# A change to a kernel

A Trainium2 kernel in raw Bass. Each change is traced through the code before it is run; then its result is given, and at the end why.

## The inputs

From the reference program:

~~~python
D_MODEL = 1024
BATCH = 1
SEQ = 1024
DEPTH = 1
DEC_BATCH = 8
DEC_SEQ = 4
PAST_LEN = 1024
PAGE_SIZE = 128
HEAD_DIM = 64
NSA_HEADS = 8
FOX_HEADS = 8
MIX_WIDTH = (NSA_HEADS + FOX_HEADS) * HEAD_DIM
NSA_KV_HEADS = 2
NSA_GROUP = NSA_HEADS // NSA_KV_HEADS
CMP_BLOCK = 32
CMP_STRIDE = 16
CMP_HIDDEN = 2 * HEAD_DIM
SLC_BLOCK = 64
N_SELECT = 16
WINDOW = 512
T5_BUCKETS = 32
T5_EXACT = T5_BUCKETS // 2
T5_MAX_DIST = 128
D_FF = -(-8 * D_MODEL // (3 * 256)) * 256
Q_BLOCK = 128
NORM_EPS = 1e-6
NEG_INF = -1e30
FORCE_SCORE = 1e4
FORGET_BIAS_INIT = 3.0
IN_SIZES = (NSA_HEADS * HEAD_DIM,) + (NSA_KV_HEADS * HEAD_DIM,) * 6 + (3 * NSA_HEADS,) + (FOX_HEADS * HEAD_DIM,) * 3 + (FOX_HEADS,)
IN_COLS = sum(IN_SIZES)
kernel_name = 'nsa_fox_hybrid_step'
_drawn_inputs = setup_inputs
def setup_inputs(seed: int = 0) -> dict:
    key = jax.random.key(seed)
    ks = jax.random.split(key, 32)
    def nrm(k, shape, scale=1.0):
        return scale * jax.random.normal(k, shape, jnp.float32)
    def gain(k, shape):
        return 1.0 + nrm(k, shape, 0.05)
    n_pages = PAST_LEN // PAGE_SIZE
    n_pool = (5 * DEC_BATCH * n_pages) // 4
    n_win = min(WINDOW, PAST_LEN)
    page_table = jax.random.permutation(ks[6], n_pool)[: DEC_BATCH * n_pages].reshape(DEC_BATCH, n_pages).astype(jnp.int32)
    return {
        'x_prompt': nrm(ks[0], (BATCH, SEQ, D_MODEL)),
        'x_sample': nrm(ks[1], (DEC_BATCH, DEC_SEQ, D_MODEL)),
        'cache_nsa_kv': nrm(ks[2], (DEPTH, n_pool, PAGE_SIZE, 4, NSA_KV_HEADS, HEAD_DIM)),
        'cache_fox_kv': nrm(ks[3], (DEPTH, n_pool, PAGE_SIZE, 2, FOX_HEADS, HEAD_DIM)),
        'cache_fox_logf': jax.nn.log_sigmoid(FORGET_BIAS_INIT + nrm(ks[4], (DEPTH, n_pool, PAGE_SIZE, FOX_HEADS))),
        'state_win_kv': nrm(ks[5], (DEPTH, DEC_BATCH, n_win, 2, NSA_KV_HEADS, HEAD_DIM)),
        'page_table': page_table,
        'rel_bias': nrm(ks[7], (T5_BUCKETS, NSA_HEADS), 0.5),
        'norm_mix_pre': gain(ks[8], (DEPTH, D_MODEL)),
        'norm_mix_post': gain(ks[9], (DEPTH, D_MODEL)),
        'norm_ffn_pre': gain(ks[10], (DEPTH, D_MODEL)),
        'norm_ffn_post': gain(ks[11], (DEPTH, D_MODEL)),
        'w_in': nrm(ks[12], (DEPTH, D_MODEL, IN_COLS), D_MODEL ** -0.5),
        'b_gate': nrm(ks[13], (DEPTH, 3, NSA_HEADS), 0.1),
        'b_forget': FORGET_BIAS_INIT + nrm(ks[14], (DEPTH, FOX_HEADS), 0.5),
        'cmp_pe': nrm(ks[15], (DEPTH, 2, CMP_BLOCK, HEAD_DIM), 0.1),
        'cmp_w1': nrm(ks[16], (DEPTH, 2, CMP_BLOCK * HEAD_DIM, CMP_HIDDEN), (CMP_BLOCK * HEAD_DIM) ** -0.5),
        'cmp_w2': nrm(ks[17], (DEPTH, 2, CMP_HIDDEN, HEAD_DIM), CMP_HIDDEN ** -0.5),
        'grp_norm_nsa': gain(ks[18], (DEPTH, NSA_HEADS * HEAD_DIM)),
        'grp_norm_fox': gain(ks[19], (DEPTH, FOX_HEADS * HEAD_DIM)),
        'w_o': nrm(ks[20], (DEPTH, MIX_WIDTH, D_MODEL), MIX_WIDTH ** -0.5),
        'w_ffn_gate': nrm(ks[21], (DEPTH, D_MODEL, D_FF), D_MODEL ** -0.5),
        'w_ffn_up': nrm(ks[22], (DEPTH, D_MODEL, D_FF), D_MODEL ** -0.5),
        'w_ffn_down': nrm(ks[23], (DEPTH, D_FF, D_MODEL), D_FF ** -0.5),
    }
def setup_inputs(seed=0):
    import zlib
    import numpy as np
    out = dict(_drawn_inputs(seed))
    spreads = {}
    factors = {}
    for name, (base, spread) in spreads.items():
        noise = np.random.default_rng([zlib.crc32(name.encode()), seed]).standard_normal(out[name].shape)
        drawn = base * np.exp(spread * noise) if base else spread * noise
        out[name] = jnp.asarray(drawn.astype(out[name].dtype))
    for name, factor in factors.items():
        out[name] = (out[name] * factor).astype(out[name].dtype)
    return out
~~~

## The kernel

This version passes the check below. Parts that the changes do not touch are left out, as marked.

~~~python
import numpy as np
import concourse.bass as bass
from concourse import mybir
from contextlib import ExitStack
F32 = mybir.dt.float32
F32R = mybir.dt.float32r
I32 = mybir.dt.int32
ACT = mybir.ActivationFunctionType
ALU = mybir.AluOpType
AX = mybir.AxisListType
P = 128
D = 1024
KD = D // P
T = 1024
QT = T // P
NS, TS = 8, 4
S = NS * TS
N = T + S
NB = N // 3
DH = 64
H = 8
# ... lines 22 to 24 left out
PAGES = PAST // PAGE
# ... lines 26 to 28 left out
CB, CS = 32, 16
# ... lines 30 to 36 left out
class Steps:
    def __init__(self, sem, names, rounds=1):
        self.sem, self.names, self.per = sem, list(names), len(names)
        self.index = {n: i for i, n in enumerate(self.names)}
        assert len(self.index) == self.per, "two steps of one name"
        self.slack = self.per if rounds > 1 else 0
        self.cursor = 0
    def start(self, eng):
        if self.slack:
            eng.sem_inc(self.sem, self.slack)
    def at(self, name, i=0, back=0):
        return i * self.per + (self.index[name] + 1 + self.slack - back * self.per)
    def wait(self, eng, name, i=0, back=0):
        if back and not self.slack:
            return
        eng.wait_ge(self.sem, self.at(name, i, back))
# ... lines 53 to 55 left out
        instruction.then_inc(self.sem, 1)
def apart(eng):
# ... lines 58 to 65 stand in the diff
        l.update(n0=n, t0=t, stored0=list(stored))
        n += 2 * l["pairs"]
        if l["turn"]:
            t += 2 * l["pairs"]
            per = [32, 48] if l["name"] == "win_kv" else [32, 32]
            l["per"] = per
            stored = [a + b * l["pairs"] for a, b in zip(stored, per)]
    return loops, n, t, stored
PLAN, NZ, NTURN, NAT_STORED = projection_plan()
TILE = {l["name"]: l["n0"] for l in PLAN}
KEY_TILES = [TILE["nsa_kv"] + 2, TILE["win_kv"]] + [TILE["fox_kv"] + k for k in range(H // 2)]
def program(nc, a, o, c):
# ... lines 78 to 80 left out
    with root:
        def sb(ctx, name, shape, dt=F32):
            return ctx.enter_context(nc.sbuf_tensor(name, shape, dt))
        def sem(name):
            return root.enter_context(nc.semaphore(name))
        psum = root.enter_context(nc.psum_tensor("psum", [P, 8, 512], F32))
        bank = [psum[:, i, :] for i in range(8)]
        zT = nc.dram_tensor("zT", (NZ, P, N), F32).ap()
        vw_nat = nc.dram_tensor("vw_nat", (T, P), F32).ap()
        negck = nc.dram_tensor("negck", (H, T), F32).ap()
        gfT = nc.dram_tensor("gfT", (GF, N), F32).ap()
        bias_tab = nc.dram_tensor("bias_tab", (H, P, 384), F32).ap()
        gates_dram = nc.dram_tensor("gates_dram", (3, NS, H * TS), F32).ap()
        kc_dram = nc.dram_tensor("kc_dram", (G * DH, NC), F32).ap()
        vc_dram = nc.dram_tensor("vc_dram", (NC, G * DH), F32).ap()
        x1_dram = nc.dram_tensor("x1_dram", (N, D), F32).ap()
        h_dram = nc.dram_tensor("h_dram", (FT, P, N), F32).ap()
        oT_dram = nc.dram_tensor("oT_dram", (2 * H * DH, N), F32).ap()
# ... lines 99 to 104 left out
        pages = sb(root, "pages", [1, NS * PAGES], I32)
        with ExitStack() as early:
            w1, chunks = early_tiles(nc, early)
# ... lines 108 to 127 left out
        w2_loaded, cleared = sem("b_w2_loaded"), sem("b_cleared")
        setup_loaded, new_loaded = sem("b_setup_loaded"), sem("b_new_loaded")
# ... lines 130 to 132 left out
        fox_loaded = [sem(f"c_fox_loaded{hp}") for hp in range(2)]
        shared_loaded = [sem(f"c_shared_loaded{n}") for n in range(2)]
# ... lines 135 to 143 stand in the diff
                ffn_out = sb(later, "ffn_out", [P, KD, N])
                x1 = sb(later, "x1", [P, QT, D])
# ... lines 146 to 149 left out
            w_o = [low[name][:, 0, e, :] for name in ("q_fox", "k_fox", "decay") for e in range(2)]
            w_o += [low["v_fox"][:, 0].rearrange("p t e d -> p (t e d)"), query_rows[:, 4 * T:5 * T]]
# ... lines 152 to 156 left out
def product(nc, dst, w_hi, w_lo, x_hi, x_lo, start, stop, onto=False):
    nc.tensor.matmul(dst, w_hi, x_hi, start=start, stop=False, skip_group_check=onto)
    nc.tensor.matmul(dst, w_hi, x_lo, start=False, stop=False, skip_group_check=onto)
# ... lines 160 to 165 stand in the diff
    return w1, ctx.enter_context(nc.sbuf_tensor("chunks", [P, 2, 2, PAGES, 2 * P], F32))
AHEAD = 46200
def ahead_tiles(nc, ctx):
    def sb(name, shape):
        return ctx.enter_context(nc.sbuf_tensor(name, shape, F32))
    sb("behind_ahead", [P, AHEAD])
    return dict(lf_rows=sb("lf_rows", [P, RN, PAGES, SEQ4, H]), q_nsa=sb("sq_nsa", [P, NS, 32]), q_fox=sb("sq_fox", [P, NS, 160]),
                k_new=sb("k_new", [P, 6, S]), lf_new=sb("lf_new", [32, RN, TS]), gates=sb("gates", [P, RN, 3]), iota=sb("iota", [P, 16]),
                bias_s=sb("bias_s", [P, P + TS]), mask_new=sb("mask_new", [P, TS + 2 * NEW]), overlap=sb("overlap", [NC, 16]),
                group_sum=sb("group_sum", [P, P]), neg_pick=sb("neg_pick", [32, SEQ4, 32]), w2k=sb("w2k", [P, 3 * DH]), w2v=sb("w2v", [P, DH]),
                pe_rows=sb("pe_rows", [CB, 2, G, DH]), ahead_end=sb("ahead_end", [P, 8]), bias_vec=sb("bias_vec", [H, 384]),
                rel=sb("rel", [33, H]), rel_rows=sb("rel_rows", [33, TS, P]), onehot=sb("onehot", [33, 384]))
def key_part_tiles(nc, ctx):
    ctx.enter_context(nc.sbuf_tensor("behind_key_parts", [P, AHEAD + 3240 + 384], F32))
    return [ctx.enter_context(nc.sbuf_tensor(name, [P, T], F32R)) for name in ("key_high", "key_low")]
def page_of(eng, pages, s, p):
    return eng.value_load(pages[0:1, s * PAGES + p:s * PAGES + p + 1], min_val=0, max_val=POOL_PAGES - 1)
def load_sequence(eng, a, pages, chunks, s, done):
    for p in range(PAGES):
        src = a["cache_nsa_kv"][0, bass.ds(page_of(eng, pages, s, p), 1)].rearrange("o p a g d -> (o p) (a g d)")[:, 0:2 * P]
        eng.dma_start(chunks[:, s // 2 % 2, s % 2, p, :], src).then_inc(done, 16)
def build_a(nc, a, o, c, env):
    (y_prompt, y_sample, nsa_kv_prompt, fox_kv_prompt, logf_prompt, win_kv_prompt,
     nsa_kv_sample, fox_kv_sample, logf_sample, win_kv_sample) = o
    ident, ones, gains, gf_nat, bank = (env[k] for k in ("ident", "ones", "gains", "gf_nat", "bank"))
    eps, pages, w1, chunks = (env[k] for k in ("eps", "pages", "w1", "chunks"))
    pages_loaded, w1_loaded, chunk_loaded = (env[k] for k in ("pages_loaded", "w1_loaded", "chunk_loaded"))
    zT, vw_nat, negck, gfT = (env[k] for k in ("zT", "vw_nat", "negck", "gfT"))
    lf_loaded, w2_loaded, cleared, setup_loaded, new_loaded = (env[k] for k in ("lf_loaded", "w2_loaded", "cleared", "setup_loaded", "new_loaded"))
    lf_rows, q_nsa, q_fox, k_new, lf_new, gates_s, bias_s = (env["ahead"][k] for k in ("lf_rows", "q_nsa", "q_fox", "k_new", "lf_new", "gates", "bias_s"))
    w2k, w2v, pe_rows, rel, rel_rows, onehot, bias_vec = (env["ahead"][k] for k in ("w2k", "w2v", "pe_rows", "rel", "rel_rows", "onehot", "bias_vec"))
    bias_tab, gates_dram = env["bias_tab"], env["gates_dram"]
    sem = env["sem"]
    ctx = ExitStack()
    with ctx:
        def sb(name, shape, dt=F32):
            return ctx.enter_context(nc.sbuf_tensor(name, shape, dt))
# ... lines 203 to 209 left out
        neg_cum = sb("neg_cum", [H, T])
        diag = sb("diag", [P, QT + 1, P])
        sb("x_rest", [P, (QT + 1) * D - 3 * N - T - (QT + 1) * P])
        with ExitStack() as first:
            w_gf = first.enter_context(nc.sbuf_tensor("w_gf", [P, KD, GF], F32))
            w_gf_hi = first.enter_context(nc.sbuf_tensor("w_gf_hi", [P, KD, GF], F32R))
            w_gf_lo = first.enter_context(nc.sbuf_tensor("w_gf_lo", [P, KD, GF], F32R))
        z_stage = sb("z_stage", [P, 2, N])
        with ExitStack() as first:
            square = first.enter_context(nc.sbuf_tensor("square", [P, D], F32))
# ... lines 220 to 224 left out
        w_ring = sb("w_ring", [P, 2, KD, P])
        w_hi = sb("w_hi", [P, 2, KD, P], F32R)
        w_lo = sb("w_lo", [P, 2, KD, P], F32R)
        gf_bias = sb("gf_bias", [GF, 1])
        key_high, key_low = env["key_high"], env["key_low"]
        key_high_set, key_low_set, key_stored = sem("key_high_set"), sem("key_low_set"), sem("key_stored")
        key_parts = env["key_parts"]
        x_loaded = [sem(f"x_loaded{t}") for t in range(QT + 1)]
        mix_gain_loaded, const_loaded, ident_loaded = sem("mix_gain_loaded"), sem("const_loaded"), sem("ident_loaded")
        w_gf_loaded, gf_loaded = sem("w_gf_loaded"), sem("gf_loaded")
        ones_set = sem("ones_set")
# ... lines 236 to 241 left out
        rel_loaded, gates_stored, tab_stored = sem("rel_loaded"), sem("gates_stored"), sem("tab_stored")
        w_loaded = [sem(f"w_loaded{s}") for s in range(2)]
# ... lines 244 to 258 stand in the diff
                for p in range(half * PAGES // 2, (half + 1) * PAGES // 2):
                    for q in range(SEQ4):
                        page = page_of(sp, pages, r * SEQ4 + q, p)
# ... lines 262 to 266 left out
            sp.dma_start(pages[:, :], a["page_table"].rearrange("s (p o) -> o (s p)", o=1)).then_inc(pages_loaded, 16)
            for s in range(2):
                sp.sem_inc(zt_stored[s], 16)
                sp.sem_inc(nat_stored[s], 16)
            sp.wait_ge(head_act, GF_ACT + 4)
            sp.wait_ge(head_dve, GF_DVE + 8)
            sp.dma_start(gfT[:, :], gfz[:, :]).then_inc(gf_stored, 16)
            sp.dma_start(negck[:, :], neg_cum[:, :]).then_inc(gf_stored, 16)
            for l in PLAN:
                def pair(i):
                    for s in range(2):
                        n = i * 2 + (l["n0"] + s)
                        sp.wait_ge(z_copied, n + 3)
                        sp.dma_start(zT[bass.ds(n, 1)].rearrange("o p n -> p (o n)"), z_stage[:, s, :]).then_inc(zt_stored[s], 16)
                    if not l["turn"]:
                        return
                    for s in range(2):
                        m = i * 2 + (l["t0"] + s)
                        sp.wait_ge(turn_copied, m * 3 + 5)
                        done = nat_stored[s]
                        if l["name"] == "win_kv":
# ... lines 288 to 290 left out
                            sp.dma_start(win_kv_sample[0, :, WIN - TS:WIN, kv].rearrange("s t g d -> s t (g d)"),
# ... lines 292 to 294 left out
                        else:
                            op, os = (nsa_kv_prompt, nsa_kv_sample) if l["name"] == "nsa_kv" else (fox_kv_prompt, fox_kv_sample)
# ... lines 297 to 301 left out
                loop(sp, l["pairs"], pair)
                if l is PLAN[0]:
                    sp.wait_ge(head_dve, GF_COPIED + 2)
                    with nc.allow_non_contiguous_dma(reason="eight numbers per token"):
                        sp.dma_start(logf_prompt[0, 0].rearrange("(t p) h -> p t h", p=P), gf_nat[:, 0:QT, 0:H]).then_inc(gf_stored, 16)
                        sp.dma_start(logf_sample[0].rearrange("s t h -> (s t) h"), gf_nat[0:S, QT, 0:H]).then_inc(gf_stored, 16)
# ... lines 308 to 316 stand in the diff
            pool.memset(w_gf[:, :, :], 0.0).then_inc(ones_set, 1)
            pool.memset(gf_bias[:, :], 0.0).then_inc(ones_set, 1)
# ... lines 319 to 321 left out
            with nc.allow_non_contiguous_dma(reason="gains are one number per row"):
                pool.dma_start(gains[:, 0, :], a["norm_mix_pre"][0].rearrange("(k p) -> p k", p=P)).then_inc(mix_gain_loaded, 16)
                pool.wait_ge(ones_set, 5)
                pool.dma_start(w_gf[:, :, 0:H], W[:, :, 2840:2848]).then_inc(w_gf_loaded, 16)
# ... lines 326 to 328 left out
            with nc.allow_non_contiguous_dma(reason="gains are one number per row"):
# ... lines 330 to 333 left out
                pool.dma_start(gf_bias[0:H, :], a["b_forget"][0].rearrange("(h o) -> h o", o=1)).then_inc(gf_loaded, 16)
                pool.dma_start(gf_bias[GATE0:GATE0 + 24, :], a["b_gate"][0].rearrange("b (h o) -> (b h) o", o=1)).then_inc(gf_loaded, 16)
            pool.memset(rel[32:33, :], NEG).then_inc(cleared, 1)
            pool.wait_ge(cleared, 1)
            pool.memset(rel_rows[:, :, :], 0.0).then_inc(cleared, 1)
            pool.memset(q_nsa[:, :, :], 0.0).then_inc(cleared, 1)
            pool.memset(q_fox[:, :, :], 0.0).then_inc(cleared, 1)
            pool.memset(w2k[:, :], 0.0).then_inc(cleared, 1)
            def spread_bias():
                pool.wait_ge(cleared, 5)
                pool.wait_ge(rel_loaded, 32)
                for t in range(TS):
                    nc.gpsimd.tensor_copy(rel_rows[:, t, :].rearrange("p (q h t) -> p q h t", q=SEQ4, t=TS)[:, :, :, t],
                                          rel[:, :].unsqueeze(1).to_broadcast([33, SEQ4, H])).then_inc(cleared, 1)
            def load_sampled():
                with nc.allow_non_contiguous_dma(reason="gates, heads and forget logs of the sampled tokens"):
                    pool.wait_ge(gf_stored, 64)
                    for br in range(3):
                        pool.dma_start(gates_dram[br].rearrange("s (h t) -> h s t", t=TS),
                                       gfT[GATE0 + br * H:GATE0 + (br + 1) * H, T:N].rearrange("h (s t) -> h s t", t=TS)).then_inc(gates_stored, 16)
                    pool.wait_ge(head_dve, TAB_COPIED + 1)
                    pool.dma_start(bias_tab, bias_vec[:, :].unsqueeze(1).to_broadcast([H, P, 384])).then_inc(tab_stored, 16)
# ... lines 356 to 362 left out
                    for s in range(NS):
                        pool.dma_start(lf_new[s % SEQ4 * H:(s % SEQ4 + 1) * H, s // SEQ4, :], gfT[0:H, T + s * TS:T + (s + 1) * TS]).then_inc(new_loaded, 16)
# ... lines 365 to 369 left out
                    for s in range(2):
                        pool.wait_ge(zt_stored[s], stored)
                    pool.wait_ge(cleared, 5)
                    for h in range(H):
# ... lines 374 to 381 stand in the diff
                if l is PLAN[0]:
                    spread_bias()
                def pair(i):
                    for s in range(2):
                        n = i * 2 + (l["n0"] + s)
                        pool.wait_ge(w_split, n + 1)
                        pool.dma_start(w_ring[:, s], W[:, :, bass.ds(i * 256 + (l["col"] + s * P), P)]).then_inc(w_loaded[s], 16)
                loop(pool, l["pairs"], pair)
                if l is PLAN[0]:
                    pool.dma_start(win_kv_sample[0, :, 0:WIN - TS].rearrange("s w a g d -> s w (a g d)"),
                                   a["state_win_kv"][0, :, TS:WIN].rearrange("s w a g d -> s w (a g d)")).then_inc(win_moved, 16)
# ... lines 393 to 395 left out
        @block.tensor
# ... lines 397 to 496 left out
        def _(act):
# ... lines 498 to 526 left out
            act.wait_ge(head_dve, GF_DVE + 5)
            nc.scalar.activation(lf_abs[:, :], lf_abs[:, :], ACT.Exp, scale=-1.0).then_inc(head_act, 1)
            act.wait_ge(head_act, GF_ACT + 3)
# ... lines 530 to 543 stand in the diff
                    j = KEY_TILES.index(n)
                    act.wait_ge(z_copied, n + 3)
                    act.wait_ge(head_pe, TAB_DONE + 1)
                    if j:
                        act.wait_ge(key_stored, 64 * j)
                    nc.scalar.copy(key_high[:, :], z_stage[:, s, 0:T]).then_inc(key_high_set, 1)
                    act.wait_ge(key_high_set, j + 1)
                    for g in range(2):
                        act.dma_start(key_parts[j, g, 0:DH], key_high[g * DH:(g + 1) * DH, :].bitcast(F32)).then_inc(key_stored, 16)
                    act.wait_ge(key_low_set, j + 1)
                    for g in range(2):
                        act.dma_start(key_parts[j, g, DH:2 * DH], key_low[g * DH:(g + 1) * DH, :].bitcast(F32)).then_inc(key_stored, 16)
                def pair(i, keys=()):
                    for s in range(2):
# ... lines 558 to 560 left out
                        act.wait_ge(nat_stored[s], i * l["per"][s] + l["stored0"][s])
                        for part in range(3):
                            act.wait_ge(turned, m * 3 + (part + 1))
                            src = bank[6 + (part if s == 0 else 1 - part) % 2]
                            if part < 2:
                                nc.scalar.copy(nat[:, s, 4 * part:4 * part + 4, :],
                                               src[:, :].rearrange("p (q n) -> p q n", q=4)).then_inc(turn_copied, 1)
                            else:
                                nc.scalar.copy(nat[0:S, s, QT, :], src[0:S, 0:P]).then_inc(turn_copied, 1)
                        if s == 1 and s in keys:
# ... lines 571 to 576 stand in the diff
            by_k = gains[:, 0, :].unsqueeze(2)
            dve.sem_inc(w_split, 2)
# ... lines 579 to 605 left out
            dve.sem_inc(z_copied, 1)
# ... lines 607 to 610 left out
            nc.vector.tensor_copy(bias_vec[:, :], bank[7][0:H, 0:384]).then_inc(head_dve, 1)
            nc.vector.tensor_copy(bias_s[:, :], bank[6][:, 0:P + TS]).then_inc(head_dve, 1)
# ... lines 613 to 627 left out
            def forget_logs():
# ... lines 629 to 634 left out
                nc.vector.tensor_tensor(gfz[0:H, :], lf_min[:, :], lf_abs[:, :], ALU.subtract).then_inc(head_dve, 1)
                dve.wait_ge(head_dve, GF_DVE + 6)
                dve.wait_ge(ones_set, 5)
                nc.vector.tensor_tensor_scan(neg_cum[:, :], ones[0:H, 0:1].to_broadcast([H, T]), gfz[0:H, 0:T], 0.0, ALU.mult, ALU.subtract).then_inc(head_dve, 2)
            for l in PLAN:
                scale = SCALE if l["name"] in ("q_n", "q_f") else 1.0
                def take(i, s, ahead=True):
                    n = i * 2 + (l["n0"] + s)
                    dve.wait_ge(z_done, n + 3)
                    dve.wait_ge(zt_stored[s], i * 16 + 16 * (l["n0"] // 2 + 1))
# ... lines 645 to 648 left out
                    last.then_inc(z_copied, 1)
                    if ahead:
                        split(n + 2, s, i * 16 + 16 * (l["n0"] // 2 + 2))
                def key_low_of(n, s):
                    j = KEY_TILES.index(n)
                    dve.wait_ge(key_high_set, j + 1)
                    nc.vector.tensor_tensor(key_low[:, :], z_stage[:, s, 0:T], key_high[:, :].bitcast(F32), ALU.subtract).then_inc(key_low_set, 1)
# ... lines 656 to 668 left out
                    take(1, 1)
                else:
# ... lines 671 to 677 stand in the diff
        return
    with eng.Fori(0, count) as i:
        body(i)
SEQ4 = 4
RN = NS // SEQ4
NEW = SEQ4 * TS
L = PAST + TS
# ... lines 685 to 696 left out
        for c, (of, _, n) in enumerate(CT_TILES):
# ... lines 698 to 721 left out
B_JOBS = compress_jobs() + [job for r in range(RN) for job in key_jobs(r) + value_jobs(r)]
# ... lines 723 to 725 left out
        self.engine = {name: engine for name, engine, _ in jobs}
        self.bank, self.before = {}, {}
        for ring, banks in self.RINGS.items():
# ... lines 729 to 802 left out
def build_b(nc, a, o, c, env):
    (y_prompt, y_sample, nsa_kv_prompt, fox_kv_prompt, logf_prompt, win_kv_prompt,
     nsa_kv_sample, fox_kv_sample, logf_sample, win_kv_sample) = o
# ... lines 806 to 811 stand in the diff
    bias_s, mask_new, overlap, group_sum, neg_pick, w2k, w2v, pe_rows = (
        env["ahead"][k] for k in ("bias_s", "mask_new", "overlap", "group_sum", "neg_pick", "w2k", "w2v", "pe_rows"))
    ctx = ExitStack()
    with ctx:
        def sb(name, shape, dt=F32, where=None):
            return (where or ctx).enter_context(nc.sbuf_tensor(name, shape, dt))
        with ExitStack() as early:
            sb("early_space", [P, EARLY], where=early)
            chunksT = sb("chunksT", [P, 2, CS, 5, DH], where=early)
# ... lines 821 to 843 left out
        v_new = sb("v_new", [NEW, RN, 2 * P + 512])
# ... lines 845 to 850 left out
        B = Banks(B_JOBS)
# ... lines 852 to 869 left out
        block = env["block"]
        @block.sync
        def _(sp):
# ... lines 873 to 927 left out
            load_fox_queries(sp, env, 0, slice(0, T // 2), env["fox_rest_loaded"])
            load_bias(sp, env, slice(2, H), env["bias_rest_loaded"])
            load_shared_keys(sp, env, 1)
        @block.gpsimd
        def _(pool):
            ids = {}
            def read_four(r):
                ids.clear()
                for p in range(PAGES):
                    for q in range(SEQ4):
                        ids[p, q] = page_of(pool, pages, r * SEQ4 + q, p)
            def load_nsa(r):
                if r:
                    PE.wait(pool, ("o_nsa", r - 1))
                for q in range(SEQ4):
                    pool.dma_start(win_rows[:, :, q, :], a["state_win_kv"][0, r * SEQ4 + q].rearrange("(t p) a g d -> p t (a g d)", p=P)).then_inc(win_loaded, 16)
# ... lines 944 to 954 stand in the diff
                for q in range(SEQ4):
                    pool.dma_start(v_new[q * TS:(q + 1) * TS, r, P:2 * P],
                                   win_kv_sample[0, r * SEQ4 + q, WIN - TS:WIN, 1].rearrange("t g d -> t (g d)")).then_inc(v_new_loaded, 16)
                pool.dma_start(v_new[:, r, 2 * P:2 * P + 512], fox_kv_sample[0, four, :, 1].rearrange("s t h d -> (s t) (h d)")).then_inc(v_new_loaded, 16)
# ... lines 959 to 964 left out
            for r in range(RN):
                with nc.allow_non_contiguous_dma(reason="four tokens of four sequences per head"):
                    DVE.wait(pool, ("ev", ("ot_nsa", r)))
                    for g in range(G):
                        for q in range(SEQ4):
                            pool.dma_start(by_head[:, g * R:(g + 1) * R, T + r * 16 + q * TS:T + r * 16 + (q + 1) * TS],
                                           o_nsaT[g * DH:(g + 1) * DH, q * 32 + g * R * TS:q * 32 + (g + 1) * R * TS].rearrange("p (h t) -> p h t", t=TS)).then_inc(nsa_out_stored, 16)
# ... lines 972 to 977 left out
        @block.tensor
        def _(pe):
            def bank_of(job):
# ... lines 981 to 986 stand in the diff
            def rows_of(q):
# ... lines 988 to 993 stand in the diff
            def compress(st):
                tiles = [(t, count) for t, (of, _, count) in enumerate(CT_TILES) if of == st]
                for t, count in tiles:
                    pe.wait_ge(chunk_loaded[t % 2], CT_LOADED[t])
                    for kv in range(2):
                        for half in range(2 * count):
                            job = ("ct", t, kv, half)
                            dst = bank_of(job)
                            for k in range(4):
                                last = nc.tensor.transpose(dst[:, k * P:(k + 1) * P], chunks[:, t % 2, half // 2, half % 2 * 4 + k, kv * P:(kv + 1) * P], ident[:, :])
# ... lines 1004 to 1006 left out
                if st == 0:
                    pe.wait_ge(cleared, CLEARED + 1)
# ... lines 1009 to 1220 left out
        def evict_ct(eng, copy, steps, job):
# ... lines 1222 to 1224 left out
            if st:
                PE.wait(eng, ("hid", 0, 1, 1))
            steps.done(copy(chunksT[:, kv, :, first + half // 2, half % 2 * 32:half % 2 * 32 + 32].rearrange("p j c -> p c j"),
                            psum[:, B.bank[job], :].rearrange("p (c j) -> p c j", j=CS)), ("ev", job))
        def evict_keys(eng, copy, steps, job):
            kind, r, n = job[:3]
            PE.wait(eng, job)
            if kind == "kf":
                slot = (n * SEQ4 + job[3]) % 12
                if n >= 3:
                    PE.wait(eng, ("use_f", r, n - 3))
                elif r:
                    PE.wait(eng, ("use_f", r - 1, 7))
                dst = kT_fox[:, slot, :]
            elif kind == "kw":
                if n == 3:
                    PE.wait(eng, ("use_w", r, 0))
                elif r:
                    PE.wait(eng, ("use_s", r - 1, 7))
                dst = kT_nsa[:, n % 3, :]
            else:
                PE.wait(eng, ("use_s", r, n - 3) if n >= 3 else ("use_w", r, n + 1))
                dst = kT_nsa[:, (n + 1) % 3, :]
            steps.done(copy(dst, psum[:, B.bank[job], :]), ("ev", job))
        @block.scalar
        def _(act):
            def turn_done(job):
                _, r, _ = job
                PE.wait(act, job)
                src = psum[:, B.bank[job], :]
# ... lines 1255 to 1261 left out
                        last = nc.scalar.copy(ptT[:, PT[kind] + n:PT[kind] + n + full, :].rearrange("p k n -> p (k n)"), src[:, k * P:(k + full) * P])
                ACTS.done(last, ("ev", job))
# ... lines 1264 to 1269 stand in the diff
                        evict_ct(act, nc.scalar.copy, ACTS, job)
                for kv in range(2):
                    for g in range(G):
# ... lines 1273 to 1275 left out
                        if st == 0 and g == 0:
                            nc.scalar.copy(pe_bias[:, kv:kv + 1], psum[:, B.bank[job], n:n + 1]).then_inc(pe_copied, 1)
# ... lines 1278 to 1280 left out
                        ACTS.done(nc.scalar.activation(hidden[:, kv, g, 0:n], psum[:, B.bank[job], 0:n], ACT.Gelu_apprx_tanh, bias=pe_bias[:, kv:kv + 1]), ("ev", job))
# ... lines 1282 to 1309 left out
            with nc.allow_non_contiguous_dma(reason="four tokens of four sequences per head"):
                store_fox(act, RN - 1, env["fox_out_last"])
        @block.vector
        def _(dve):
            def bank(job):
                PE.wait(dve, job)
                return psum[:, B.bank[job], :]
# ... lines 1317 to 1319 left out
            def weigh(kind, r, s, at, br):
                ACTS.wait(dve, (f"exp_{kind}", r))
                f = stat[:, at + 8:at + 9]
                DVE.done(nc.vector.reciprocal(f, stat[:, at + 4:at + 5]), (f"rec_{kind}", r))
                DVE.wait(dve, (f"rec_{kind}", r))
                if br is not None:
# ... lines 1326 to 1331 stand in the diff
                        evict_ct(dve, nc.vector.tensor_copy, DVE, job)
                        if job[1:] == (0, 1, 3):
                            dve.wait_ge(pe_turned, 1)
                            dve.wait_ge(cleared, CLEARED + 1)
                            for kv in range(2):
                                last = nc.vector.tensor_copy(chunksT[:, kv, :, 4, 0:2], psum[:, 7, kv * CB:(kv + 1) * CB].rearrange("p (c j) -> p j c", c=2))
# ... lines 1338 to 1343 left out
            dve.wait_ge(new_loaded, 16 * NEW_LOADS)
            nc.vector.memset(bias_c[:, 0:55], 0.0).then_inc(bias_c_set, 1)
            nc.vector.tensor_copy(bias_c[:, 55:63], bias_s[:, 15:P:16]).then_inc(bias_c_set, 1)
            nc.vector.tensor_tensor(bias_new[:, :].rearrange("p (q t) -> p q t", t=TS), mask_new[:, TS + NEW:TS + 2 * NEW].rearrange("p (q t) -> p q t", t=TS),
                                    bias_s[:, P:P + TS].unsqueeze(1).to_broadcast([P, SEQ4, TS]), ALU.add).then_inc(bias_c_set, 1)
# ... lines 1349 to 1446 left out
KINDS = ("slc", "win", "fox")
# ... lines 1448 to 1496 left out
    first, before, holder, at = [], [], [None] * 4, 0
# ... lines 1498 to 1502 left out
        before.append(max([holder[b] for b in banks if holder[b] is not None], default=None))
# ... lines 1504 to 1563 left out
def query_tiles(nc, ctx):
    def sb(name, shape):
        return ctx.enter_context(nc.sbuf_tensor(name, shape, F32))
# ... lines 1567 to 1569 left out
    q_nsa, k_slc, k_win = [ctx.enter_context(nc.sbuf_tensor(name, [P, n, T], F32R)) for name, n in (("q_nsa", 4), ("k_slc", G), ("k_win", G))]
# ... lines 1571 to 1609 left out
def low_tiles(nc, ctx):
    def sb(name, shape, dt=F32):
        return ctx.enter_context(nc.sbuf_tensor(name, shape, dt))
    return dict(bias=sb("bias", [P, H, 2 * P]), causal=sb("causal", [P, P]), band=sb("band", [P, P]), decay=sb("decay", [P, 2, 2, T]),
                v_fox=sb("v_fox", [P, 2, QT, 2, DH]), q_fox=sb("q_fox", [P, 2, 2, T]), k_fox=sb("k_fox", [P, 2, 2, T]))
def low_parts(nc, ctx):
    ctx.enter_context(nc.sbuf_tensor("behind_parts", [P, H * 2 * P + 2 * P + 4 * T + 4 * QT * DH], F32))
    q_parts, k_parts = [ctx.enter_context(nc.sbuf_tensor(name, [P, 4, T], F32R))[:, :, :].rearrange("p (b e) t -> p b e t", e=2) for name in ("q_parts", "k_parts")]
    return dict(q_parts=q_parts, k_parts=k_parts, high_fox=ctx.enter_context(nc.sbuf_tensor("high_fox", [P, 2, P], F32R)))
C_END = 50944
def high_tile(nc, ctx):
    ctx.enter_context(nc.sbuf_tensor("behind_high", [P, C_END + 2 * QT * DH], F32))
    return ctx.enter_context(nc.sbuf_tensor("high_nsa", [P, 2, P], F32R))
def expanded_tiles(nc, ctx):
    ctx.enter_context(nc.sbuf_tensor("behind_expanded", [P, 3 * KD * N], F32))
    return ctx.enter_context(nc.sbuf_tensor("bias_cmp", [P, H, 120], F32)), ctx.enter_context(nc.sbuf_tensor("bias_cx", [P, 2, 2, 4, DH], F32))
# ... lines 1626 to 1631 left out
def last_tiles(nc, ctx):
    ctx.enter_context(nc.sbuf_tensor("behind_squares", [P, C_END], F32))
    return ctx.enter_context(nc.sbuf_tensor("squares", [P, 2, QT, DH], F32))
def build_c(nc, a, o, c, env, mixT, low, w_o, w_o_loaded, squares):
# ... lines 1636 to 1638 left out
    zT, vw_nat, negck, oT_dram, bias_tab, kc_dram, vc_dram = (env[k] for k in ("zT", "vw_nat", "negck", "oT_dram", "bias_tab", "kc_dram", "vc_dram"))
    sem = env["sem"]
# ... lines 1641 to 1645 left out
    q_fox, k_fox, high_fox, v_fox, decay, bias, causal, band = (low[k] for k in ("q_parts", "k_parts", "high_fox", "v_fox", "decay", "bias", "causal", "band"))
    high_nsa = env["high_nsa"]
    ctx = ExitStack()
    with ctx:
        def sb(name, shape, dt=F32):
            return ctx.enter_context(nc.sbuf_tensor(name, shape, dt))
# ... lines 1652 to 1668 left out
        ring = [psum[:, 4 + b, :] for b in range(3)]
# ... lines 1670 to 1703 left out
        block = env["block"]
# ... lines 1705 to 1723 left out
        def _(pe):
            pe.wait_ge(filled, 2)
            def scores(u):
# ... lines 1727 to 1752 left out
                of = "fox" if kind == "fox" else "nsa"
# ... lines 1754 to 1763 left out
            def turn(u):
# ... lines 1765 to 1768 left out
                        last = nc.tensor.transpose(place(("turn", g))[:, j * P:(j + 1) * P], probs[:, u % 4, (at + j) * P:(at + j + 1) * P], ident[:, :])
                    last.then_inc(turned, 1)
            def values(p):
# ... lines 1772 to 1790 left out
                col = (KINDS.index(kind) + 1) * P
# ... lines 1792 to 1989 left out
                nc.vector.tensor_copy(dst, place(("turn", g))[:, 0:n * P]).then_inc(copied["V"], 1)
# ... lines 1991 to 2093 left out
FFN_BASE = 20320
# ... lines 2095 to 2100 left out
def placed(nc, name, address, shape, dt=F32):
    with ExitStack() as ctx:
        ctx.enter_context(nc.sbuf_tensor("behind_" + name, [P, (address - FFN_BASE) // 4], F32))
        return ctx.enter_context(nc.sbuf_tensor(name, shape, dt))
# ... lines 2105 to 2241 left out
def build_d(nc, a, o, env, mixT, w_o, w_o_loaded, squares, hf_hi, hf_lo, tiles, x1, yT):
# ... lines 2243 to 2256 left out
    x1_dram, gains, psum, sem, ident, ones, eps = (env[k] for k in ("x1_dram", "gains", "psum", "sem", "ident", "ones", "eps"))
    ctx = ExitStack()
    with ctx:
        def sb(name, shape, dt=F32):
            return ctx.enter_context(nc.sbuf_tensor(name, shape, dt))
# ... lines 2262 to 2341 left out
        with nc.Block() as block:
# ... lines 2343 to 2412 left out
            def _(pe):
# ... lines 2414 to 2419 left out
                def turn(t):
# ... lines 2421 to 2517 left out
                for g in range(DOWN_GROUPS):
                    half, step = divmod(g, DOWN_STEPS)
                    EV.wait(pe, ("w_lo", g))
                    for q in range(FG):
# ... lines 2522 to 2526 left out
                        for c in range(2):
                            for b in range(3):
# ... lines 2529 to 2532 left out
                                tok, col = slice(b * NB, (b + 1) * NB), slice(c * P, (c + 1) * P)
# ... lines 2534 to 2835 left out
                        SV.done(nc.vector.tensor_tensor(weights(m, f"S{x}"), weights(m, one), weights(m, other), op), ("S", m, x))
# ... lines 2837 to 2969 left out
def constants():
# ... lines 2971 to 2983 left out
    head = row // TS
# ... lines 2985 to 2998 left out
~~~

## The check

Each version is built for the chip and then run in the instruction-level simulator with its race detector on. The run must end, and the outputs must be finite and agree with the reference within bounds. A version can fail by a data race, a semaphore race, a deadlock, NaN or inf, wrong values, a read of memory that it has not written, or a refusal by the build. The simulator fills memory that was never written with NaN and refuses most reads of bytes that still belong to an earlier tile.

## Change 1, to the kernel above

~~~diff
--- before.py
+++ after.py
@@ -58,8 +58,8 @@
     eng.nop(nofuse=True)
 def projection_plan():
     loops = [dict(name="q_n", col=0, pairs=2, turn=False), dict(name="nsa_kv", col=512, pairs=2, turn=True),
-             dict(name="win_kv", col=1024, pairs=1, turn=True), dict(name="q_f", col=1304, pairs=2, turn=False),
-             dict(name="fox_kv", col=1816, pairs=4, turn=True)]
+             dict(name="win_kv", col=1024, pairs=1, turn=True), dict(name="fox_kv", col=1816, pairs=4, turn=True),
+             dict(name="q_f", col=1304, pairs=2, turn=False)]
     n = t = 0
     stored = [16, 16]
     for l in loops:
@@ -135,9 +135,11 @@
         bias_rest_loaded, fox_rest_loaded = sem("c_bias_rest_loaded"), sem("c_fox_rest_loaded")
         chunk_loaded = [sem(f"chunk_loaded{n}") for n in range(2)]
         env = dict(locals())
-        build_a(nc, a, o, c, env)
         middle = root.enter_context(ExitStack())
         env["block"] = middle.enter_context(nc.Block())
+        env["z_copied"], env["turn_copied"] = sem("z_copied"), sem("turn_copied")
+        env["zt_stored"], env["nat_stored"] = [sem(f"zt_stored{s}") for s in range(2)], [sem(f"nat_stored{s}") for s in range(2)]
+        build_a(nc, a, o, c, env)
         build_b(nc, a, o, c, env)
         with ExitStack() as ffn:
             with ExitStack() as later:
@@ -160,6 +162,10 @@
     return nc.tensor.matmul(dst, w_lo, x_hi, start=False, stop=stop, skip_group_check=onto)
 TURN_BANKS = (0, 1, 2, 6, 7)
 EARLY = KD * N + 2 * 2 * PAGES * 2 * P
+def projected(eng, env):
+    for s in range(2):
+        eng.wait_ge(env["zt_stored"][s], 16 + 16 * (NZ // 2))
+        eng.wait_ge(env["nat_stored"][s], NAT_STORED[s])
 def early_tiles(nc, ctx):
     w1 = ctx.enter_context(nc.sbuf_tensor("w1", [P, 2, CB, P], F32))
     ctx.enter_context(nc.sbuf_tensor("w1_rest", [P, KD * N - 2 * CB * P], F32))
@@ -244,15 +250,12 @@
         w_high = sem("w_high")
         w_split = sem("w_split")
         z_done = sem("z_done")
-        z_copied = sem("z_copied")
-        zt_stored = [sem(f"zt_stored{s}") for s in range(2)]
+        z_copied, turn_copied, zt_stored, nat_stored = (env[k] for k in ("z_copied", "turn_copied", "zt_stored", "nat_stored"))
         turned = sem("turned")
-        turn_copied = sem("turn_copied")
-        nat_stored = [sem(f"nat_stored{s}") for s in range(2)]
         gf_stored = sem("gf_stored")
         win_moved = sem("win_moved")
         W = a["w_in"][0].rearrange("(k p) n -> p k n", p=P)
-        block = ctx.enter_context(nc.Block())
+        block = env["block"]
         @block.sync
         def _(sp):
             def load_lf(r, half):
@@ -308,9 +311,7 @@
                     sp.wait_ge(pages_loaded, 16)
                 if l is not PLAN[-1]:
                     load_lf(*LF_SEAM[l["name"]])
-            for s in range(2):
-                sp.wait_ge(zt_stored[s], 16 + 16 * (NZ // 2))
-                sp.wait_ge(nat_stored[s], NAT_STORED[s])
+            projected(sp, env)
             sp.wait_ge(gf_stored, 64)
         @block.gpsimd
         def _(pool):
@@ -374,8 +375,7 @@
                         g, p, e = h // R, h // 2, h % 2
                         pool.dma_start(q_nsa[g * DH:(g + 1) * DH, :, h * TS:(h + 1) * TS],
                                        zT[TILE["q_n"] + p, e * DH:(e + 1) * DH, T:N].rearrange("d (s t) -> d s t", t=TS)).then_inc(new_loaded, 16)
-                        pool.dma_start(q_fox[e * DH:(e + 1) * DH, :, p * 40 + e * TS:p * 40 + (e + 1) * TS],
-                                       zT[TILE["q_f"] + p, e * DH:(e + 1) * DH, T:N].rearrange("d (s t) -> d s t", t=TS)).then_inc(new_loaded, 16)
+                    pool.dma_start(k_new[:, 2:6, :], zT[TILE["fox_kv"]:TILE["fox_kv"] + 4, :, T:N].rearrange("n p t -> p n t")).then_inc(new_loaded, 16)
                     pool.dma_start(k_new[:, 0, :], zT[TILE["nsa_kv"] + 2, :, T:N]).then_inc(new_loaded, 16)
                     pool.dma_start(k_new[:, 1, :], zT[TILE["win_kv"], :, T:N]).then_inc(new_loaded, 16)
             for l in PLAN:
@@ -530,14 +530,12 @@
             nc.scalar.activation(lf_abs[:, :], lf_abs[:, :], ACT.Ln, bias=1.0).then_inc(head_act, 1)
             act.sem_inc(turn_copied, 2)
             for l in PLAN:
-                if l["name"] == "q_f":
-                    act.wait_ge(gf_stored, 64)
+                if l["name"] == "fox_kv":
                     for kv in range(2):
                         for half in range(2):
                             act.dma_start(w1[half * DH:(half + 1) * DH, kv], a["cmp_w1"][0, kv].rearrange("(t d) n -> d t n", d=DH)).then_inc(w1_loaded, 16)
+                    act.wait_ge(gf_stored, 64)
                     act.wait_ge(pages_loaded, 16)
-                    for b in range(4):
-                        load_sequence(act, a, pages, chunks, b, chunk_loaded[b // 2])
                 if not l["turn"]:
                     continue
                 def key_parts_of(n, s):
@@ -571,6 +569,8 @@
                             key_parts_of(i * 2 + l["n0"] + 1, s)
                 for i in range(l["pairs"]):
                     pair(i, [s for s in range(2) if l["n0"] + 2 * i + s in KEY_TILES])
+                    if l["name"] == "fox_kv":
+                        load_sequence(act, a, pages, chunks, i, chunk_loaded[i // 2])
             act.wait_ge(key_stored, 64 * len(KEY_TILES))
         @block.vector
         def _(dve):
@@ -671,7 +671,7 @@
                     for i in range(l["pairs"]):
                         n = l["n0"] + 2 * i
                         pair(i, ahead=n + 2 < NZ, keys=[s for s in range(2) if n + s in KEY_TILES])
-LF_SEAM = {"q_n": (0, 0), "nsa_kv": (0, 1), "win_kv": (1, 0), "q_f": (1, 1)}
+LF_SEAM = {"q_n": (0, 0), "nsa_kv": (0, 1), "win_kv": (1, 0), "fox_kv": (1, 1)}
 def loop(eng, count, body):
     if count == 1:
         body(0)
@@ -806,6 +806,7 @@
     ident, psum, sem, pages, w1, chunks = (env[k] for k in ("ident", "psum", "sem", "pages", "w1", "chunks"))
     pages_loaded, w1_loaded, chunk_loaded = (env[k] for k in ("pages_loaded", "w1_loaded", "chunk_loaded"))
     zT, oT_dram, kc_dram, vc_dram = (env[k] for k in ("zT", "oT_dram", "kc_dram", "vc_dram"))
+    z_copied, turn_copied = env["z_copied"], env["turn_copied"]
     lf_loaded, w2_loaded, cleared, setup_loaded, new_loaded = (env[k] for k in ("lf_loaded", "w2_loaded", "cleared", "setup_loaded", "new_loaded"))
     nsa_out_stored, fox_out_stored, filled, k_cmp, v_cmp = (env[k] for k in ("nsa_out_stored", "fox_out_stored", "filled", "k_cmp", "v_cmp"))
     lf_rows, q_nsa, q_fox, k_new, lf_new, gates, iota = (env["ahead"][k] for k in ("lf_rows", "q_nsa", "q_fox", "k_new", "lf_new", "gates", "iota"))
@@ -944,11 +945,17 @@
                 for p in range(PAGES):
                     for q in range(SEQ4):
                         pool.dma_start(nsa_page[:, p, q, :], a["cache_nsa_kv"][0, bass.ds(ids[p, q], 1)].rearrange("o p a g d -> (o p) (a g d)")[:, 2 * P:4 * P]).then_inc(nsa_loaded[p // 4], 16)
-            pool.memset(chunksT[:, :, :, 4, :], 0.0).then_inc(cleared, 1)
-            pool.dma_start(k_new[:, 2:6, :], zT[TILE["fox_kv"]:TILE["fox_kv"] + 4, :, T:N].rearrange("n p t -> p n t")).then_inc(new_loaded, 16)
             pool.wait_ge(pages_loaded, 16)
             read_four(0)
+            pool.wait_ge(z_copied, NZ + 2)
+            projected(pool, env)
+            pool.memset(chunksT[:, :, :, 4, :], 0.0).then_inc(cleared, 1)
             load_nsa(0)
+            with nc.allow_non_contiguous_dma(reason="four tokens of a head"):
+                for h in range(H):
+                    p, e = h // 2, h % 2
+                    pool.dma_start(q_fox[e * DH:(e + 1) * DH, :, p * 40 + e * TS:p * 40 + (e + 1) * TS],
+                                   zT[TILE["q_f"] + p, e * DH:(e + 1) * DH, T:N].rearrange("d (s t) -> d s t", t=TS)).then_inc(new_loaded, 16)
             for r in range(RN):
                 four = slice(r * SEQ4, (r + 1) * SEQ4)
                 pool.dma_start(v_new[:, r, 0:P], nsa_kv_sample[0, four, :, 3].rearrange("s t g d -> (s t) (g d)")).then_inc(v_new_loaded, 16)
@@ -981,6 +988,10 @@
                 before = B.before[job]
                 if before is not None:
                     ENG[B.engine[before]].wait(pe, ("ev", before))
+                else:
+                    pe.wait_ge(z_copied, NZ + 1 if B.bank[job] < 3 else NZ + 2)
+                    if B.bank[job] >= 6:
+                        pe.wait_ge(turn_copied, 2 + 3 * NTURN)
                 return psum[:, B.bank[job], :]
             def wait_ev(job):
                 ENG[B.engine[job]].wait(pe, ("ev", job))
@@ -988,6 +999,7 @@
                 return slice(q * 32, (q + 1) * 32)
             def turn_positions():
                 pe.wait_ge(w2_loaded, 64)
+                pe.wait_ge(turn_copied, 2 + 3 * NTURN)
                 for kv in range(2):
                     last = nc.tensor.transpose(psum[:, 7, kv * CB:(kv + 1) * CB], pe_rows[:, kv].rearrange("t g d -> t (g d)"), ident[0:CB, 0:CB])
                 last.then_inc(pe_turned, 1)
@@ -1264,6 +1276,7 @@
             def exponent(kind, r, s, at):
                 DVE.wait(act, (f"max_{kind}", r))
                 ACTS.done(nc.scalar.activation(s[:, :], s[:, :], ACT.Exp, bias=stat[:, at:at + 1], scale=1.0, accum_out=stat[:, at + 4:at + 5]), (f"exp_{kind}", r))
+            projected(act, env)
             for st in range(2):
                 for job, engine, _ in compress_jobs():
                     if engine == "A" and job[0] == "ct" and CT_TILES[job[1]][0] == st:
@@ -1326,6 +1339,7 @@
                     DVE.done(nc.vector.tensor_tensor(f, f, gates[:, r, br:br + 1], ALU.mult), (f"fac_{kind}", r))
                     DVE.wait(dve, (f"fac_{kind}", r))
                 DVE.done(nc.vector.tensor_scalar(s[:, :], s[:, :], f, None, ALU.mult), (f"gate_{kind}", r))
+            projected(dve, env)
             for st in range(2):
                 for job, engine, _ in compress_jobs():
                     if engine == "V" and job[0] == "ct" and CT_TILES[job[1]][0] == st:
~~~

### Trace

1. Hunks in order.
- PLAN: fox_kv moves before q_f, so n0, t0, stored0, TILE and KEY_TILES change.
- program: A shares the Block of B; z_copied, turn_copied, zt_stored and nat_stored go into env.
- `projected` is new: two zt_stored and two nat_stored waits.
- build_a: takes the semaphores and the block from env.
- SP tail: the same four waits, through `projected`.
- load_sampled: q_fox loads leave, the k_new[:, 2:6] load enters.
- ACT: w1 loads precede the gf_stored wait; chunk loads are spread over the fox_kv pairs.
- LF_SEAM: key q_f becomes fox_kv.
- build_b: names; Pool waits, a moved chunksT memset, q_fox loads.
- PE: waits for banks without a previous job, and in turn_positions.
- ACT and DVE: `projected` before the compress loops.

2. Plan numbers. q_n takes tiles 0-3, nsa_kv 4-7, win_kv 8-9, fox_kv 10-17, q_f 18-21, so NZ = 22. Turned pairs are 2+1+4, so NTURN = 14. stored starts at [16, 16]; nsa_kv adds 64 each, win_kv 32 and 48, fox_kv 128 each, giving NAT_STORED [240, 256], independent of q_f. KEY_TILES is [6, 8, 10, 11, 12, 13], ascending, so the rule `act.wait_ge(key_stored, 64 * j)` still meets j in program order.

3. Can the new final values be reached? SP waits `n + 3` for tile n, so tile 21 brings z_copied to 24 = NZ + 2. `act.sem_inc(turn_copied, 2)` plus 42 copies gives 44 = 2 + 3*NTURN. zt_stored[s] gets 16 + 11*16 = 192, which is the number in `projected`. No wait is above the final total, so none asks for too much.

4. Does a loop body depend on fox_kv being last? DVE's printed branch is `pair(i, ahead=n + 2 < NZ, ...)`: for q_f, n = 18 gives 20 < 22, true; n = 20 gives 22 < 22, false. Thus no split of weight tile 22 is asked for. Pool loads tile n after `w_split, n + 1`, seeded with 2. SP's `load_lf` runs after every loop but the last; the new dictionary has q_n, nsa_kv, win_kv and fox_kv. PE's projection loop is left out, so it cannot be checked.

5. load_sampled: does `stored` cover tiles 10-13, which `k_new[:, 2:6, :]` now reads from zT? Its wait is `pool.wait_ge(zt_stored[s], stored)`. Tile 13 (s = 1) lands when zt_stored[1] reaches 16 + 16*7 = 128. The line setting `stored` and the call's place are left out. A value formed from TILE["fox_kv"] (10) would be 96, too small; one formed from the last loop's first tile (18) would be 160, enough. The printed lines do not decide, and this stays the chief open point. k_new is a root-side ahead tile, written once, so its destination is not at issue.

6. ACT: may w1 be loaded before gf_stored reaches 64? w1 is 2*32*128 = 8192 floats padded to KD*N = 8448, and chunks follow it up to 16640. gf_stored guards stores out of gfz, neg_cum and gf_nat. neg_cum, diag and x_rest fill out a region of (QT+1)*D = 9216 floats. Whether that region starts at the base, under w1, or at 8448, under chunks, depends on lines 203 to 209, left out. The 8448 padding fits a KD*N tile beneath w1 and the head's region beneath chunks; the chunk loads do still follow `act.wait_ge(gf_stored, 64)`. ACT's place in the order is unchanged: it has already copied the turns of win_kv, hence PE projections through tile 9 have run. No fault is visible, though the placement is inferred.

7. Chunk loads: i = 0, 1 increment chunk_loaded[0], i = 2, 3 chunk_loaded[1], each with 8 pages, into slots `s // 2 % 2, s % 2`. The same 16 DMAs per semaphore as before. `pages_loaded` is awaited ahead of the value_load. These DMAs wait on nothing issued later, so ACT cannot block.

8. Merged block: SBUF reuse. Formerly the block's end separated A from B. Pool's first B write is the chunksT memset, behind `z_copied, NZ + 2` and `projected`. Stored tiles imply that DVE read the banks, that PE finished the matmuls, and that z_stage and nat have been read. By the Trainium skill (DMA page) the full 16 means all the data has landed, and the totals here are full ones. ACT and DVE wait likewise before evict_ct writes chunksT. SP finishes A with `projected` and gf_stored. These close z_stage, nat, w_hi, w_lo and the x operands.

9. What of key_high and key_low? They sit behind AHEAD + 3624 floats, above the ahead tiles. Their last reads are DMAs counted in key_stored; ACT waits `64 * 6` before B. Pool, SP and DVE do not wait there directly. B's printed tiles begin at EARLY and the ahead tiles bound them at 46200, so no printed B write reaches the key parts. key_parts in DRAM is read by load_shared_keys at SP's end of B, after left-out waits that would pass through ACT's steps.

10. PSUM. A tile needs three banks of NB = 352 columns, and turns use bank 6 and 7. In bank_of with no predecessor, banks 0-2 wait z_copied 23 (tile 20, s = 0), others 24; banks 6-7 also wait turn_copied 44. A job with a predecessor waits for that job's eviction, which follows the first wait. Bank 7 in turn_positions gets its own turn_copied wait. ACT's turn reads are done at 44. The skill's PSUM page warns that two engines in one bank collide; here the readers of A have finished before PE writes.

Does bank 0-2 belong to s = 0? The projection code is left out; the count NZ + 1 fits only that reading.

11. Pool order in B. `cleared` reaches CLEARED + 1 through the moved memset; PE and DVE wait for exactly that, and Pool's memset needs only A's completion, so there is no cycle. q_fox loads: zT tiles 18-21 are complete by `projected`; the memset of q_fox was awaited through `cleared, 5` in load_sampled. They add 8 to new_loaded while one k_new load moved across, so 16*NEW_LOADS is unchanged. v_new reads nsa_kv_sample, win_kv_sample and fox_kv_sample after nat_stored is full. DMA issue from Pool is legal.

12. Cross waits. PE waits z_copied from DVE, DVE waits zt_stored from SP, SP waits z_copied and turn_copied: each refers to A work earlier in program order. No engine needs a B step to end A.

bias_tab and gates_dram: tab_stored and gates_stored are awaited in left-out lines if at all; SP's load_bias comes late in B, after PE-linked waits.

13. Weighing. The new waits name each resource that the removed barrier guarded, the counts are exact, and the reordered plan keeps its seams. The riskiest new access is the k_new load of tiles 10-13, held by `pool.wait_ge(zt_stored[s], stored)` with an unseen value; next is w1 ahead of gf_stored. If either failed, it would be as a data race. The forecast is a pass, with that reserve.

Verdict before the run: it passes the check (chance of passing: 64 in 100).

### Result

The version failed with a data race.

~~~text
RaceCondition: Single-core race (core 0)
WRITE(v_new) without proper synchronization with prior op READ(key_high) that updates key_stored to 336, but this WRITE only waited on key_stored >= 320. Both are SDMA packets (numbered per (queue, engine) ring, over the whole run, in the order their producers registered them): prior is packets on HWDGE queue of Activation (qActDynamicHW) engines 0,1,2,3,4,5,6,7,8,9,10,11,12,13,14,15 (#32 on engine 0); current is packets on SWDGE queue 0 (qPoolDynamic) engines 0,1,2,3,4,5,6,7,8,9,10,11,12,13,14,15 (#116 on engine 0): different DMA queues, and nothing but a waited semaphore orders packets acros [cut]
Prior Instruction I-2920 : ACT DMACopy wait:S[key_high_set]>=6 out=[dt.float32@key_parts_set+1310720:[[1024, 64], [1, 1024]]] in=[dt.float32@key_high_set:[[1024, 64], [1, 1024]]] queue=qActDynamicHW mode=Copy oob_is_err=True cce_op=AluOpType.bypass single_packet=False ant_dge_precooked=False  update:S[key_stored]+=16
Current Instruction I-5925 :  PL DMACopy out=[dt.float32@v_new_set:[[1536, 16], [1, 128]]] in=[dt.float32@out_6_set+384:[[512, 16], [1, 128]]] queue=qPoolDynamic mode=Copy oob_is_err=True cce_op=AluOpType.bypass single_packet=False ant_dge_precooked=False  update:S[b_v_new_loaded]+=16
~~~

## Trying a fix

The message has ACT's DMA reading key_high for tile index j = 5 raise key_stored to 336, while Pool's DMA into v_new is ordered only after 320. Each of six KEY_TILES adds four increments of 16, so the total is 384. Merging A into B's Block removed the barrier that put ACT's final wait before Pool's B writes; `projected` names only zt_stored and nat_stored. The message is cut after its queue explanation. A repair must supply key_stored >= 384 to every engine that enters B; `projected` serves all four callers. The same slip likely touches bias_vec: its tile ends where key_high starts, after ahead_end, and the DMA to bias_tab that reads it is counted only in tab_stored. `projected` should hold that too.

~~~diff
--- before.py
+++ after.py
@@ -139,4 +139,5 @@
         env["block"] = middle.enter_context(nc.Block())
         env["z_copied"], env["turn_copied"] = sem("z_copied"), sem("turn_copied")
+        env["key_stored"], env["tab_stored"] = sem("key_stored"), sem("tab_stored")
         env["zt_stored"], env["nat_stored"] = [sem(f"zt_stored{s}") for s in range(2)], [sem(f"nat_stored{s}") for s in range(2)]
         build_a(nc, a, o, c, env)
@@ -164,4 +165,6 @@
 EARLY = KD * N + 2 * 2 * PAGES * 2 * P
 def projected(eng, env):
+    eng.wait_ge(env["key_stored"], 64 * len(KEY_TILES))
+    eng.wait_ge(env["tab_stored"], 16)
     for s in range(2):
         eng.wait_ge(env["zt_stored"][s], 16 + 16 * (NZ // 2))
@@ -234,5 +237,5 @@
         gf_bias = sb("gf_bias", [GF, 1])
         key_high, key_low = env["key_high"], env["key_low"]
-        key_high_set, key_low_set, key_stored = sem("key_high_set"), sem("key_low_set"), sem("key_stored")
+        key_high_set, key_low_set, key_stored = sem("key_high_set"), sem("key_low_set"), env["key_stored"]
         key_parts = env["key_parts"]
         x_loaded = [sem(f"x_loaded{t}") for t in range(QT + 1)]
@@ -246,5 +249,5 @@
         GF_SPLIT, TAB_COPIED, INVERTED, GF_DVE, GF_COPIED = 0, 3, 5, 7, 15
         GF_DONE, TAB_DONE, SPREAD, GF_TURNED = 0, 3, 4, 7
-        rel_loaded, gates_stored, tab_stored = sem("rel_loaded"), sem("gates_stored"), sem("tab_stored")
+        rel_loaded, gates_stored, tab_stored = sem("rel_loaded"), sem("gates_stored"), env["tab_stored"]
         w_loaded = [sem(f"w_loaded{s}") for s in range(2)]
         w_high = sem("w_high")
~~~

All 24 key-part stores end before Pool, SP, ACT or DVE passes `projected`, and key_low_set orders DVE's reads of key_high before the last of them. The counts 384 and 16 follow from printed DMAs of A and need no B step, so no cycle appears. The semaphore total is unchanged. The risk is another A resource, guarded only by the lost Block end in left-out lines, whose race was hidden behind this one. Chance of passing: 72 in 100.

The patched version passed the check.

The pass confirms that waiting for the full `key_stored` total cures the race; the patched version was not run on a chip. The patch adds more order than the message asks: SP and DVE wait as well as Pool. The try's "every engine that enters B" is false: only accesses in B that reuse the bytes of the key parts or read `key_parts` in DRAM need that order, and PE, which enters B, does not call `projected`. The `tab_stored` wait rests on a guess that a tile of B lies over `bias_vec`; the lines that would place such a tile are left out, and no run tested the wait alone.

## Why change 1 failed

The deciding rule is in the message and the Trainium skill's DMA page: only a waited completion semaphore orders DMAs across queues. Before the change, the end of A's own Block, with ACT's wait for the full total inside it, stood between the two DMAs. A chip could therefore store corrupted keys; not run, and the window may be rare.

The trace in hindsight. Step 9 went wrong. It noted that "Pool, SP and DVE do not wait there directly", then closed with "the ahead tiles bound them at 46200, so no printed B write reaches the key parts". `AHEAD` is where the ahead tiles begin, and nothing printed makes it an upper limit for B's tiles. `v_new`, which `sb("v_new", ...)` allocates and Pool writes, was never placed. Its address depends on left-out lines; that it shares bytes with `key_high` is known from the message.

The printed code gave warning. The ahead tiles before `bias_vec` count 3230 floats and `bias_vec` 384, which rounding each tile up to 8 floats would bring to the 3240 + 384 of `key_part_tiles`. `rel`, `rel_rows` and `onehot` follow there, so the key parts likely lie on bytes that are already reused, and step 9's "above the ahead tiles" does not hold for those three.

Step 13's claim that the new waits "name each resource that the removed barrier guarded" was therefore false. Its two reserves, the `k_new` load and the early `w1` load, both stand in the patched version. The counts in steps 2, 3 and 5 recount correctly.

To carry over. When a block boundary between two kernel phases is replaced by semaphore waits, list every access of the first phase that may still be in flight, DMAs included, and check that each conflicting access of the second phase to the same bytes is ordered after its completion, which for a DMA means the full count. A wait on the engine that issued a DMA covers another queue's DMAs only where their issue is itself ordered after that wait.
